# A change to a kernel

A Trainium2 kernel in raw Bass. Each change is traced through the code before it is run; then its result is given, and at the end why.

## The inputs

From the reference program:

~~~python
D_MODEL = 1024
BATCH = 1
SEQ = 256
DEPTH = 2
N_MIXERS = 2
EPS = 1e-6
LRU_WIDTH = 1280
LRU_BLOCKS = 10
LRU_BLOCK_W = LRU_WIDTH // LRU_BLOCKS
LRU_CONV = 4
LRU_C = 8.0
N_HEADS = 16
HEAD_DIM = 64
N_KV = 4
GROUP = N_HEADS // N_KV
N_BRANCH = 3
CMP_BLOCK = 32
CMP_STRIDE = 16
CMP_HIDDEN = 256
SEL_BLOCK = 64
N_SELECT = 8
WINDOW = 512
Q_BLOCK = 64
FORCED_BONUS = 1e4
NEG = -1e30
Q_COLS = N_HEADS * HEAD_DIM
KV_COLS = 2 * N_KV * HEAD_DIM
NSA_IN = Q_COLS + N_BRANCH * KV_COLS + N_BRANCH * N_HEADS
D_FF = 3072
FFN_CONV = 3
GRID_W = 64
CTX_LEN = 256
CONV_W = 512
CONV_K = 31
NA_HEADS = 8
NA_W = NA_HEADS * HEAD_DIM
NA_KH_MAX = 8
NA_KW = 16
NA_QCW = 16
NA_KCW = 32
NA_NCB = GRID_W // NA_QCW
GQA_Q_HEADS = 8
GQA_KV_HEADS = 2
GQA_Q_W = GQA_Q_HEADS * HEAD_DIM
GQA_KV_W = GQA_KV_HEADS * HEAD_DIM
Q_BLOCK_2 = 128
FFN_HIDDEN = ((8 * D_MODEL + 767) // 768) * 256
ROPE_THETA = 10000.0
NEG_2 = -1e30
IN_WIDTH = sum(IN_SPLITS)
_drawn_inputs = setup_inputs
def setup_inputs(seed=0):
    out = dict(first_inputs(seed))
    for name, value in second_inputs(seed + 1).items():
        if name != "x":
            out[name + "_2"] = value
    return out
def setup_inputs(seed=0):
    import zlib
    import numpy as np
    out = dict(_drawn_inputs(seed))
    spreads = {}
    factors = {'lru_gate_b': 3.116,
     'nsa_cmp_b1': 8.0,
     'ffn_conv_b': 3.666,
     'b_mod_2': 4.288,
     'norm1_g_2': 6.2,
     'norm2_g_2': 2.696,
     'conv_b_2': 8.0,
     'conv_ln_g_2': 6.082,
     'conv_ln_b_2': 8.0,
     'na_rpb_2': 8.0,
     'q_norm_g_2': 8.0,
     'k_norm_g_2': 8.0}
    for name, (base, spread) in spreads.items():
        noise = np.random.default_rng([zlib.crc32(name.encode()), seed]).standard_normal(out[name].shape)
        drawn = base * np.exp(spread * noise) if base else spread * noise
        out[name] = __import__('jax').numpy.asarray(drawn.astype(out[name].dtype))
    for name, factor in factors.items():
        out[name] = (out[name] * factor).astype(out[name].dtype)
    return out
~~~

## The kernel

This version passes the check below. Parts that the changes do not touch are left out, as marked.

~~~python
import itertools
import numpy as np
import concourse.bass as bass
from concourse import mybir
from contextlib import ExitStack
F32 = mybir.dt.float32
F32R = mybir.dt.float32r
ALU = mybir.AluOpType
ACT = mybir.ActivationFunctionType
AX = mybir.AxisListType.X
P = 128
D = 1024
KD = D // P
S = 256
# ... lines 15 to 22 left out
HEADS = 16
DH = 64
KV = 4
GROUP = HEADS // KV
CMP_BLOCK, CMP_STRIDE = 32, 16
NCMP = (S - CMP_BLOCK) // CMP_STRIDE + 1
CMPW = 32
HID = 256
CW = 512
KC = CW // P
# ... lines 33 to 36 left out
GRID = 64
NEG = -1e30
TILES = 32
HALF = TILES // 2
SLOTS = 4
JOB = 8
# ... lines 43 to 70 left out
def with_dots(stage, tiles):
    parts, done, jobs = [], 0, tiles // JOB
# ... lines 73 to 115 left out
MOD_FIRST, _c = {}, 0
for _name in DOTS_AT:
    MOD_FIRST[_name] = _c
    _c += len(DOTS_AT[_name])
assert _c == 48 == len(STAGE_HALVES["mod"])
LATENT_ONLY = 32
DOTS_BEFORE = list(itertools.accumulate([8 if i < LATENT_ONLY else 4 for i in range(48)], initial=0))
# ... lines 123 to 130 stand in the diff
    for _b in range(3):
        BANKS += [(f"gates{_l}{_b}", (2,) * 4), (f"branch{_l}{_b}", (2,) * 4)]
    BANKS += [(f"out{_l}", (2,) * 4), (f"mlp_in{_l}a", (HALF_A,) * 4), (f"mlp_out{_l}a", (2,) * 4),
              (f"mlp_in{_l}b", (HALF_B,) * 4), (f"mlp_out{_l}b", (2,) * 4)]
USED, _c = {}, [0] * 8
for _name, _uses in BANKS:
    USED[_name] = list(_c)
# ... lines 138 to 145 left out
    def __init__(self, base=0):
        self.base, self.k, self.per, self.n = base, 0, 0, None
    def next(self, k=1):
        if self.n is None:
            self.base += k
            return self.base
        self.k += k
        return self.n * self.per + (self.base + self.k)
# ... lines 154 to 166 left out
        for c, _ in counts:
# ... lines 168 to 181 left out
    for c, _ in counts:
        c.leave(count)
def attention_jobs(layer=None):
    if layer is None:
        return [("nsa", t, p, q) for t in range(HEADS // 2) for q in range(2) for p in range(2)]
    tiles = (0, 2) if layer == 0 else (0,)
    return [(kind, t, p, q0 + q) for kind in ("gqa", "na") for t in range(4) for q0 in tiles for q in range(2) for p in range(2)]
def head_of(kind, t, p):
    if kind == "nsa":
        return 2 * GROUP * (t // GROUP) + GROUP * p + t % GROUP
    return 2 * t + p if kind == "na" else t + 4 * p
# ... lines 193 to 201 left out
def used(v, kind, q):
    n = len(key_blocks(kind, q)) * P
    return v.rearrange("p (b k) -> p b k", b=2)[:, :, 0:n] if kind == "nsa" else v[:, 0:n].unsqueeze(1)
def used_pair(v, kind, q):
    n = len(key_blocks(kind, q)) * P
    return v.rearrange("p h (b k) -> p (h b) k", b=2)[:, :, 0:n] if kind == "nsa" else v[:, :, 0:n]
def program(nc, wstream, params_in, consts_in, rpb_in, c_in, x_in, out):
    ctx = ExitStack()
    with ctx:
        def sb(name, shape, kind=F32):
# ... lines 212 to 244 left out
        def part(at, *shape):
            n = int(np.prod(shape))
            assert at + n <= ARENA, at + n
            a = arena[:, at:at + n]
            if len(shape) == 2:
                a = a.rearrange("p (a b) -> p a b", b=shape[1])
            if len(shape) == 3:
                a = a.rearrange("p (a b c) -> p a b c", b=shape[1], c=shape[2])
            return a
        def par(name, i=0, n=1):
            return prm[:, PARAM[name] + i:PARAM[name] + i + n]
        def con(name, i, n):
            return cst[:, CONST[name] + i:CONST[name] + i + n]
        ident, rope = (con(n, 0, P) for n in ("ident", "rope"))
# ... lines 259 to 265 left out
        n_q = part(0, KD, S)
        n_kc = part(2048, 2, KV, S)
        n_k = part(4096, 2, KV // 2, S)
        n_v = part(6144, 2, 512)
        n_gate = part(7168, 2, 48)
# ... lines 271 to 278 stand in the diff
        n_c = (part(14112, D), part(15136, D))
        n_c2 = (part(2048, D), part(2048 + D, D))
        n_hv = part(13088, 2 * KV, P)
        a_u = part(0, 2 * KC, S + 2 * HALO)
        a_u3 = a_u.rearrange("p (c s) t -> p c s t", s=2)
        a_rpb = part(2304, 8 * 6, GRID)
# ... lines 285 to 294 left out
        s_p = part(17152, 4, S2)
# ... lines 296 to 307 left out
        s_max = small[:, 48:56]
        s_sum = small[:, 56:64]
        s_rec = small[:, 64:72]
# ... lines 311 to 313 left out
        head_root = small[:, 148:188]
        banks = ctx.enter_context(nc.psum_tensor("ps", [P, 8, 512], F32))
        ps = [banks[:, i, :] for i in range(8)]
# ... lines 317 to 323 stand in the diff
        weights_rounded, weights_ready, weights_used = (sem(n) for n in ("weights_rounded", "weights_ready", "weights_used"))
        pool_written = sem("pool_written")
        params_landed, x_landed, rpb_landed, ctx_landed = sem("params_landed"), sem("x_landed"), sem("rpb_landed"), sem("ctx_landed")
        acc_full = [sem(f"acc_full{b}") for b in range(8)]
        acc_free = [sem(f"acc_free{b}") for b in range(8)]
# ... lines 329 to 338 left out
        act_tile_ready = sem("act_tile_ready")
        dve_tile_ready = sem("dve_tile_ready")
        pe_aux_full, pe_aux_free = sem("pe_aux_full"), sem("pe_aux_free")
        operand_ready = sem("operand_ready")
        act_operand_ready = sem("act_operand_ready")
        score_full, score_max, prob_exp, prob_ready = (sem(n) for n in ("score_full", "score_max", "prob_exp", "prob_ready"))
        turned_full, turned_ready, o_full, o_free = (sem(n) for n in ("turned_full", "turned_ready", "o_full", "o_free"))
        dve_step, act_step, pool_step = sem("dve_step"), sem("act_step"), sem("pool_step")
        c_landed, c_ready, mod_summed, c_copied = sem("c_landed"), sem("c_ready"), sem("mod_summed"), sem("c_copied")
        rpb_ready = sem("rpb_ready")
# ... lines 349 to 352 left out
        decay_ready, pads_ready, first_done = sem("decay_ready"), sem("pads_ready"), sem("first_done")
# ... lines 354 to 375 left out
        def _(sp):
# ... lines 377 to 380 left out
            def free(v, turn):
                o = v - SLOTS
                if HALF_KIND[o] == SPLIT:
                    sp.wait_ge(weights_ready, turn * (SLOTS * HALF // JOB) + (LAST_JOB[o] + 1))
                elif HALF_KIND[o] == DIRECT:
                    sp.wait_ge(raw_used, turn * SLOTS + (PLACE[o] + 1))
                else:
                    sp.wait_ge(mod_summed, DOTS_BEFORE[PLACE[o] + 1])
# ... lines 389 to 418 left out
        def _(pool):
# ... lines 420 to 516 left out
        def _(pe):
# ... lines 518 to 522 left out
            def mm(*a, **k):
                ins = nc.tensor.matmul(*a, **k)
                if state["release"]:
                    ins.then_inc(state["release"], 1)
                state["release"], state["closing"] = state["closing"], None
                return ins
# ... lines 529 to 553 left out
            def free(stage, b, n):
                pe.wait_ge(acc_free[b], n + USED[stage][b])
# ... lines 556 to 634 left out
            def turned_group(banks, own, stage, width, after=None):
                per = JOB * P // width if width > P else KD
                for k in range(KD):
# ... lines 638 to 643 left out
                    for q, b in enumerate(own):
# ... lines 645 to 648 left out
                        if k == KD - 1:
                            ins.then_inc(acc_full[b], 1)
                job_done()
            def hidden_out(stage, chunks, src, N, ready):
                split = isinstance(src, list)
                w = None if split else raw(stage)
                for m in range(KD):
# ... lines 656 to 668 left out
                    ins.then_inc(acc_full[m % 4], 1)
                if split:
                    job_done()
            def score_pair(layer, v):
                kind, t, _, q = attention_jobs(layer)[2 * v]
                qs = slice(q * P, (q + 1) * P)
                if v >= 2:
                    pe.wait_ge(prob_exp, jobs_done.base + 2 * v - 2)
                for p in range(2):
                    rows_ = slice(DH * p, DH * p + DH)
                    bank = score_pairs[v % 2][:, p, :]
                    if kind == "nsa":
                        nk = (q + 1) * P
                        ins = mm(bank.rearrange("p (b k) -> p b k", b=2)[:, :, 0:nk], n_q[rows_, t, qs],
                                 n_k[rows_, :, t // GROUP, 0:nk], start=True, stop=True)
                    else:
                        a = 0 if q < 2 else S
                        key = a_nak[rows_, t, a:S2] if kind == "na" else a_gk[rows_, a:S2]
# ... lines 687 to 693 stand in the diff
                for v in range(pairs + 3):
                    if begun <= v < pairs:
                        score_pair(layer, v)
                    if v >= 4 and v % 2 == 0:
                        i = 2 * (v - 4)
                        kind, t, _, q = jobs[i]
# ... lines 700 to 705 stand in the diff
                        pT = n_pT if kind == "nsa" else a_pT
                        terms = []
                        for p in range(2):
                            head = head_of(kind, t, p)
                            if kind == "nsa":
                                g = head // GROUP
# ... lines 712 to 723 left out
                        for n in range(last + 1):
                            for p in range(2):
                                val, pr, first = terms[p][n]
                                ins = mm(out_banks[out_ % 2][DH * p:DH * p + DH, first * P:S], val, pr, start=n == 0, stop=n == last)
                        ins.then_inc(o_full, 1)
                    if 2 <= v < pairs + 2:
# ... lines 730 to 744 stand in the diff
            pe.wait_ge(x_summed, 1)
            mm(psO[:, 0:S], ones[:], scaled[:, 0, :], start=True, stop=True).then_inc(x_mean, 1)
            gate_w = raw("lru_gate")
            def lru_gates(a, b):
                for n in range(a, b):
                    bank = 4 + n % 4
                    free("lru_gate", bank, n // 4)
                    pe.wait_ge(acc_free[n % 4], USED["lru_in"][n % 4] + n // 4 + 1)
                    mm(acc[bank][:, 0:S], gate_w(2 * n), l_x[:, n, :], start=True, stop=True)
                    mm(acc[bank][:, S:S2], gate_w(2 * n + 1), l_x[:, n, :], start=True, stop=True).then_inc(acc_full[bank], 1)
# ... lines 755 to 762 left out
            for k in range(KL):
                pe.wait_ge(operand_ready, oper.next())
                for m in range(KD):
                    b, _ = out_bank("lru_out", m)
# ... lines 767 to 769 left out
                    if k == KL - 1:
                        ins.then_inc(acc_full[b], 1)
# ... lines 772 to 787 left out
                ins = nc.tensor.matmul(psT[:, 2 * q:2 * q + 2], rs[:, q * P:(q + 1) * P], con("ident", 0, 2), start=True, stop=True)
# ... lines 789 to 794 left out
            ins.then_inc(acc_full[2], 1)
            job_done()
            turned_group("nsa_v", (0, 1), ("nsa_v", 0), 512)
            pe.wait_ge(consts_landed, 16)
            pe.wait_ge(acc_free[2], USED["nsa_gate"][2] + 1)
            free("gate_turned", 3, 0)
            for q in range(2):
# ... lines 802 to 844 stand in the diff
            def dual(l):
                N = S2 if l == 0 else S
# ... lines 847 to 860 left out
                ins.then_inc(acc_full[0], 1)
                job_done()
                w = job(f"in{l}", 13)
                for m in range(2):
# ... lines 865 to 869 left out
                    ins.then_inc(acc_full[2 + m], 1)
                job_done()
                def turn(c):
                    src = a_gq[:, c, :] if c < 4 else a_gk
                    bank = c if c < 4 else 0
                    pe.wait_ge(acc_free[bank], USED[f"gq{l}" if c < 4 else f"gkv{l}"][bank] + 1)
# ... lines 876 to 885 left out
                def spread_key():
                    pe.wait_ge(operand_ready, oper.next())
# ... lines 888 to 951 left out
        def _(act):
            tiles, scaled_c, jobs_done, sums, tokens = (Count() for _ in range(5))
            cen = Count()
            def full(stage, b, n):
                act.wait_ge(acc_full[b], n + (USED[stage][b] + 1))
            def freed(stage, b, n):
                act.wait_ge(acc_free[b], n + (USED[stage][b] + 1))
            def go(o, i, f, **k):
                return nc.scalar.activation(o, i, f, **k)
# ... lines 961 to 969 left out
            def shifted(tiles, l, shift, slot=0, mid=None):
                for n, (k, s) in enumerate(tiles):
                    act.wait_ge(scaled_ready, scaled_c.next())
                    go(h_at[S if l else S2][0][:, k, s * S:(s + 1) * S], scaled[:, slot + n % (8 - slot), :], ACT.Identity,
                       bias=mods[:, l, shift + k, s:s + 1]).then_inc(h_rounded, 1)
# ... lines 975 to 983 left out
            def after(stage):
                return lambda k: freed(stage, *out_bank(stage, k))
            def copy(stage, b, n, o, i, func=ACT.Copy, **k):
                full(stage, b, n)
                go(o, i, func, **k).then_inc(acc_free[b], 1)
# ... lines 989 to 1008 left out
            for j in range(16):
# ... lines 1010 to 1013 left out
                if j < KL:
                    full("lru_in", j % 4, j // 4)
                    go(l_x[:, j, :], acc[j % 4][:, 0:S], ACT.Identity, scale=par("lru_cw", j * CONV_L + CONV_L - 1),
                       bias=par("lru_cb", j)).then_inc(first_tap, 1)
# ... lines 1018 to 1038 left out
            def ffn(l):
# ... lines 1040 to 1042 left out
                for k in range(KD):
# ... lines 1044 to 1046 left out
                    if l == 0:
                        if k >= 4:
                            act.wait_ge(sums_ready, sums.base + max(k - 4, 1))
# ... lines 1050 to 1052 left out
                for n, j, i in steps(act, 12, peel=1):
                    ahead(st, 4 * j, i)
                    if isinstance(n, int) and n == 0:
                        root_of(S, psO, D, (mean_ready, 2) if l else (sums_ready, sums.base))
                        if l:
                            act.wait_ge(ctx_mean, 1)
                            go(rs[:, S:S2], psT[:, 0:S], ACT.Sqrt, scale=1.0 / D, bias=eps[:]).then_inc(ctx_root, 1)
                    for e in range(2):
                        ahead(st, 4 * j + 1 + e, i)
                        freed(st, e, n)
                        act.wait_ge(acc_free[2 + e], n + USED[st][2 + e])
                        go(f_gelu[:, e, :], f_conv[:, e, :], ACT.Gelu_apprx_tanh).then_inc(act_tile_ready, 1)
# ... lines 1065 to 1068 left out
                for g in range(KD * KF1 // JOB):
# ... lines 1070 to 1072 left out
                    if l == 1 and g >= 5 and g % 3 == 2:
                        m = g // 3 - 1
                        after("ffn_out1")(m)
                        if m >= 2:
                            act.wait_ge(gained_summed, m - 1)
                        go(gained[:, m % 2, :], x[:, m, 0:S], ACT.Square, scale=par("final_g", m)).then_inc(squares_gained, 1)
                        if 1 <= m <= KD // 2:
                            act.wait_ge(ctx_gain_ready, 1)
# ... lines 1081 to 1093 stand in the diff
                        act.wait_ge(turned_full, base // 2 + u + 1)
                        if u >= 2:
                            act.wait_ge(o_full, base // 4 + (u - 2) // 2 + 1)
                        pT = n_pT if kind == "nsa" else a_pT
                        if kind == "nsa" and u == 0:
                            act.wait_ge(c_copied, 2)
                        go(used_pair(pT[:, (2 * u) % 4:(2 * u) % 4 + 2, :], kind, q), used_pair(turn_pair, kind, q), ACT.Copy).then_inc(turned_ready, 1)
                    if v < pairs:
                        kind, t, _, q = jobs[2 * v]
                        act.wait_ge(score_max, base // 2 + v + 1)
                        for p in range(2):
                            j = 2 * v + p
                            o, i = (used(w, kind, q) for w in (s_p[:, j % 4, :], score_pairs[v % 2][:, p, :]))
                            for br in range(2 if kind == "nsa" else 1):
                                c = (j % 4) * 2 + br if kind == "nsa" else (j % 4) * 2
                                factor = {"scale": head_root[:, 8 * q + 2 * t + p:8 * q + 2 * t + p + 1]} if kind == "gqa" else {}
                                ins = go(o[:, br, :], i[:, br, :], ACT.Exp, bias=s_max[:, c:c + 1], accum_out=s_sum[:, c:c + 1], **factor)
                            ins.then_inc(prob_exp, 1)
                    if v >= 5 and v % 2 == 1:
                        n = 2 * (v - 5)
                        kind, t, _, q = jobs[n]
                        out_ = (base + n) // 4
# ... lines 1116 to 1121 stand in the diff
            for g in range(8):
                ahead("nsa_q", g)
                if g == 0:
                    root_of(S, psO, D, (mean_ready, 1))
# ... lines 1126 to 1132 left out
            for g in range(4):
                ahead("nsa_v", g)
            for q in range(2):
                copy("nsa_v", q, 0, n_v[:, q, :], acc[q][:], scale=rs_token[:, 2 * q:2 * q + 1])
# ... lines 1137 to 1148 stand in the diff
                after("ffn_out1")(KD - 1)
                go(part(17152 + 2 * S, S), x[:, KD - 1, 0:S], ACT.Square)
                go(last_gained, x[:, KD - 1, 0:S], ACT.Square, scale=par("final_g", KD - 1)).then_inc(squares_ready, 1)
# ... lines 1152 to 1154 left out
                go(tok[:, 4:8], tok[:, 4:8], ACT.Sqrt, scale=1.0 / D, bias=eps[:]).then_inc(root_ready, 1)
            def dual(l):
# ... lines 1157 to 1163 left out
                for n in range(2):
                    for m in range(4):
                        if n + m:
                            ahead(f"in{l}", 4 * n + m)
                        if m >= 2:
                            e = m - 2
                            act.wait_ge(acc_free[e], USED[f"conv_in{l}"][e] + n)
# ... lines 1171 to 1173 left out
                for m in range(4):
                    ahead(f"in{l}", 8 + m)
                    if m < 2:
                        act.wait_ge(acc_free[m], USED[f"conv_in{l}"][m] + 2)
# ... lines 1178 to 1190 left out
                for m in range(4):
                    ahead(f"in{l}", 18 + m)
                    copy(f"nak{l}", m, 0, a_nak[:, m, :], acc[m][:])
                    if m == 2:
                        act.wait_ge(head_summed, l + 1)
                        go(head_root[:, 0:8 * (N // P)], head_sums[:, 0:8 * (N // P)], ACT.Sqrt, scale=1.0 / DH, bias=eps[:])
                        go(head_root[:, 32:40], head_sums[:, 32:40], ACT.Sqrt, scale=1.0 / DH, bias=eps[:]).then_inc(head_rooted, 1)
                        go(tok[:, 14:15], eps[:], ACT.Exp)
                for m in range(4):
                    ahead(f"in{l}", 22 + m)
                def nav_copies():
# ... lines 1202 to 1208 stand in the diff
                    else:
                        full(f"branch{l}{br - 1}", 3, 1)
# ... lines 1211 to 1214 left out
                for br in range(3):
# ... lines 1216 to 1231 left out
                    if br == 1:
                        for c in range(KC):
                            act.wait_ge(centred, cen.next())
                            go(a_cy[:, c, 0:N], a_cy[:, c, 0:N], ACT.Silu, scale=par("ln_g", l * KC + c),
                               bias=par("ln_b", l * KC + c)).then_inc(act_operand_ready, 1)
# ... lines 1237 to 1267 left out
        def _(dve):
            V = nc.vector
            step, roots, at, sums, aux, turn_c, jobs_done, rounded, hn, spreads = (Count() for _ in range(10))
            def link(ins):
                ins.then_inc(dve_step, 1)
                dve.wait_ge(dve_step, step.next())
            def full(stage, b, n):
                dve.wait_ge(acc_full[b], n + (USED[stage][b] + 1))
# ... lines 1276 to 1440 left out
            def ffn(l):
# ... lines 1442 to 1444 left out
                for n, j, i in steps(dve, 12, (step, 2 * CONV_F + 2), (at, 2), peel=1):
                    if l and isinstance(n, int) and n == 1:
                        dve.wait_ge(ctx_root, 1)
                        V.reciprocal(rs[:, S:S2], rs[:, S:S2]).then_inc(ctx_root_ready, 1)
                    for e in range(2):
                        if isinstance(n, int) and n + e == 0:
                            dve.wait_ge(root_ready, roots.next())
                            V.reciprocal(rs[:, 0:S], rs[:, 0:S]).then_inc(root_inverted, 1)
# ... lines 1453 to 1467 left out
                    for e in range(2):
                        full(st, 2 + e, n)
                        V.tensor_tensor(acc[2 + e][:, 0:S], acc[2 + e][:, 0:S], rs[:, 0:S], ALU.mult).then_inc(dve_step, 1)
                        ahead(st, 4 * j + 2 + e, i)
                        dve.wait_ge(dve_step, step.next())
# ... lines 1473 to 1532 stand in the diff
                if g:
                    ahead("nsa_q", g)
                full("nsa_q", g % 4, g // 4)
                V.scalar_tensor_tensor(out=n_q[:, g, :], in0=acc[g % 4][:, 0:S], scalar=DH ** -0.5, in1=rs[:, 0:S], op0=ALU.mult,
# ... lines 1537 to 1545 left out
            for kv in range(2):
                dve.wait_ge(acc_free[2 * kv + 1], USED["nsa_kv"][2 * kv + 1] + 1)
# ... lines 1548 to 1553 left out
                ins.then_inc(operand_ready, 1)
# ... lines 1555 to 1557 left out
                if kv == 1:
                    ahead("nsa_gate", 0)
                    full("nsa_gate", 2, 0)
                    V.tensor_tensor(acc[2][0:48, 0:S], acc[2][0:48, 0:S], rs[0:48, 0:S], ALU.mult).then_inc(gate_scaled, 1)
                    for g in range(4):
# ... lines 1563 to 1594 stand in the diff
                link(V.tensor_tensor(s_cr, s_cr, n_gate[:, q, 0:HEADS], ALU.mult))
                link(V.tensor_tensor(sc3, sc3, s_cr.unsqueeze(2).broadcast_to([P, HEADS, NCMP]), ALU.mult))
# ... lines 1597 to 1606 stand in the diff
                for m in range(KD):
                    out_jobs(stage, chunks, m)
                    dots(stage, m, m_c)
# ... lines 1610 to 1620 left out
            def both_roots():
# ... lines 1622 to 1624 left out
                V.tensor_tensor(tok[:, 4:8], tok[:, 8:12], psT[:, 4:8], ALU.mult).then_inc(second_mean, 1)
# ... lines 1626 to 1629 left out
            def dual(l):
# ... lines 1631 to 1645 left out
                V.tensor_tensor(a_rpb, a_rpb, con("na_mask", 0, GRID).unsqueeze(1).broadcast_to([P, 48, GRID]), ALU.add).then_inc(rpb_ready, 1)
# ... lines 1647 to 1818 left out
def pairs(w, half, width=2 * P):
# ... lines 1820 to 1825 left out
        for part in parts:
# ... lines 1827 to 1840 left out
    kv = w[:, D:D + 1536].reshape(D, 3, 2, KV * DH)
# ... lines 1842 to 1846 left out
    put("cmp", *[tiles_of(a["nsa_cmp_w1"][0, i]) for i in range(2)])
    put("nsa_out", tiles_of(a["nsa_w_out"][0].reshape(HEADS, DH, D)[order].reshape(D, D)))
# ... lines 1849 to 1876 left out
    for name, key in (("lru_g", "lru_norm_g"), ("nsa_g", "nsa_norm_g"), ("ffn_g", "ffn_norm_g"), ("final_g", "final_norm_g"),
                      ("norm1", "norm1_g_2"), ("norm2", "norm2_g_2"), ("final2", "final_g_2"), ("lru_cb", "lru_conv_b"),
                      ("gate_b", "lru_gate_b"), ("a_param", "lru_a_param"), ("ffn_cb", "ffn_conv_b"), ("cmp_b1", "nsa_cmp_b1"),
                      ("b_mod", "b_mod_2"), ("conv_b", "conv_b_2"), ("ln_g", "conv_ln_g_2"), ("ln_b", "conv_ln_b_2")):
        put(name, col(a[key]))
    for name, key in (("lru_cw", "lru_conv_w"), ("ffn_cw", "ffn_conv_w"), ("conv_w", "conv_w_2")):
        put(name, taps(a[key]))
    put("cmp_pos", a["nsa_cmp_pos"][0].reshape(2, HALF, P).transpose(2, 0, 1))
    for name, key in (("q_g", "q_norm_g_2"), ("k_g", "k_norm_g_2")):
        put(name, np.concatenate([a[key].T, a[key].T], axis=0))
# ... lines 1887 to 1899 left out
    both = np.concatenate([a["x"][0].T.reshape(KD, P, S), a["ctx_2"][0].T.reshape(KD, P, S)], axis=2)
# ... lines 1901 to 1915 left out
~~~

## The check

Each version is built for the chip and then run in the instruction-level simulator with its race detector on. The run must end, and the outputs must be finite and agree with the reference within bounds. A version can fail by a data race, a semaphore race, a deadlock, NaN or inf, wrong values, a read of memory that it has not written, or a refusal by the build. The simulator fills memory that was never written with NaN and refuses most reads of bytes that still belong to an earlier tile.

## Change 1, to the kernel above

~~~diff
--- before.py
+++ after.py
@@ -123,8 +123,8 @@
 assert _c == 48 == len(STAGE_HALVES["mod"])
 BANKS = [("lru_in", (5,) * 4), ("lru_gate", (0, 0, 0, 0, 3, 3, 2, 2)), ("lru_out", (1,) * 8),
          ("ffn_in0", (12,) * 4), ("ffn_out0", (2,) * 4), ("nsa_q", (2,) * 4), ("nsa_kv", (2,) * 4),
-         ("nsa_gate", (0, 0, 1, 0)), ("nsa_v", (1, 1, 0, 0)), ("gate_turned", (0, 0, 0, 1)), ("cmp", (1,) * 4),
-         ("cmp2", (1, 1, 0, 0)), ("nsa_out", (2,) * 4), ("ffn_in1", (12,) * 4), ("ffn_out1", (2,) * 4)]
+         ("nsa_gate", (0, 0, 1, 0)), ("nsa_v", (1, 1, 0, 0)), ("gate_turned", (0, 0, 0, 1)), ("cmp", (2, 2, 0, 0)),
+         ("cmp2", (0, 0, 0, 0, 0, 0, 1, 1)), ("nsa_out", (2,) * 4), ("ffn_in1", (12,) * 4), ("ffn_out1", (2,) * 4)]
 for _l in range(DEPTH):
     BANKS += [(f"conv_in{_l}", (2,) * 4), (f"gq{_l}", (1,) * 4), (f"gkv{_l}", (1, 0, 1, 1)),
               (f"naq{_l}", (1,) * 4), (f"nak{_l}", (1,) * 4), (f"nav{_l}", (1, 1, 0, 0, 0, 0, 1, 1))]
@@ -271,8 +271,8 @@
         n_gate_rows = part(5120, S)
         n_blk = part(7264, 32, KV * NCMP)
         n_hid = part(9184, 4, KV * CMPW)
-        n_ck = part(9696, 1, KV * NCMP)
-        n_cv = part(9760, KV, DH)
+        n_ck = part(9696, KV * NCMP)
+        n_cs = part(16672, 2, HEADS * NCMP)
         n_vz = part(10016, HEADS, DH)
         n_pc = part(11040, 2, HEADS * CMPW)
         n_pcT = part(12064, 2, KV, P)
@@ -317,7 +317,7 @@
         acc, psS, psT, psO = ps, ps[4:6], ps[6], ps[7]
         head_turns, head_sums, key_factor = (ps[4], ps[5]), ps[6], ps[3]
         score_pairs, turn_pair, out_banks = (banks[:, 4:6, :], banks[:, 2:4, :]), banks[:, 6:8, :], (ps[0], ps[1])
-        cmp_banks = (psS, (psT, psO))
+        cmp_scores = [ps[q][:, 0:HEADS * NCMP] for q in range(2)]
         nav_banks = (0, 1, 6, 7)
         landed = [sem(f"landed{s}") for s in range(SLOTS)]
         raw_used = sem("raw_used")
@@ -687,7 +687,7 @@
                         qq = (a_naq if kind == "na" else a_gq)[rows_, t, qs]
                         ins = mm(bank[:, 0:S2 - a], qq, key, start=True, stop=True)
                 ins.then_inc(score_full, 1)
-            def softmax(layer=None, begun=0):
+            def softmax(layer=None, begun=0, after={}):
                 jobs = attention_jobs(layer)
                 pairs = len(jobs) // 2
                 base = jobs_done.base
@@ -700,6 +700,8 @@
                         out_ = (base + i) // 4
                         if out_ >= 2:
                             pe.wait_ge(o_free, out_ - 1)
+                        if layer is None and i == 0:
+                            pe.wait_ge(pe_aux_free, 2)
                         if layer is not None and i < 8:
                             pe.wait_ge(acc_free[out_ % 2], USED[f"nav{layer}"][out_ % 2] + 1)
                         pe.wait_ge(turned_ready, (base + i) // 2 + 2)
@@ -730,15 +732,17 @@
                         u = v - 2
                         kind, t, _, q = jobs[2 * u]
                         pe.wait_ge(prob_ready, base + 2 * u + 2)
-                        if layer is not None and u == 0:
-                            for b in nav_banks[2:]:
-                                pe.wait_ge(acc_free[b], USED[f"nav{layer}"][b] + 1)
+                        if u == 0:
+                            for b in (6, 7):
+                                pe.wait_ge(acc_free[b], USED["cmp2" if layer is None else f"nav{layer}"][b] + 1)
                         if u >= 1:
                             pe.wait_ge(turned_ready, base // 2 + u)
                         for p in range(2):
                             for b in turned_blocks(kind, q):
                                 ins = nc.tensor.transpose(turn_pair[:, p, b * P:(b + 1) * P], s_p[:, (2 * u + p) % 4, b * P:(b + 1) * P], ident)
                         ins.then_inc(turned_full, 1)
+                    if v in after:
+                        after[v]()
                 jobs_done.base += len(jobs)
             pe.wait_ge(ones_ready, 1)
             squares.next(KD)
@@ -802,43 +806,48 @@
                 ins = nc.tensor.transpose(acc[3][:, q * 48:(q + 1) * 48], n_gate_rows[0:48, q * P:(q + 1) * P], ident[0:48, 0:48])
             ins.then_inc(acc_full[3], 1)
             w = raw("cmp")
-            for kv in range(2):
-                pe.wait_ge(operand_ready, oper.next())
-                for m in range(2):
-                    free("cmp", 2 * kv + m, 0)
-                    for jj in range(HALF):
-                        ins = mm(acc[2 * kv + m][:, 0:KV * NCMP], w((2 * kv + m) * HALF + jj), n_blk[:, kv * HALF + jj, :], start=jj == 0, stop=jj == HALF - 1)
-                    ins.then_inc(acc_full[2 * kv + m], 1)
+            def cmp_hidden(kv, m):
+                free("cmp", m, kv)
+                for jj in range(HALF):
+                    ins = mm(acc[m][:, 0:KV * NCMP], w((2 * kv + m) * HALF + jj), n_blk[:, kv * HALF + jj, :], start=jj == 0, stop=jj == HALF - 1)
+                ins.then_inc(acc_full[m], 1)
+            pe.wait_ge(operand_ready, oper.next())
+            cmp_hidden(0, 0)
+            pe.wait_ge(mod_summed, DOTS_BEFORE[MOD_FIRST["nsa_out"]])
+            score_pair(None, 0)
+            cmp_hidden(0, 1)
+            pe.wait_ge(acc_free[3], USED["gate_turned"][3] + 1)
+            score_pair(None, 1)
+            pe.wait_ge(operand_ready, oper.next())
+            cmp_hidden(1, 0)
+            free("cmp2", 6, 0)
             for m in range(2):
                 pe.wait_ge(acc_free[m], USED["cmp"][m] + 1)
-            free("cmp2", 0, 0)
             for m in range(2):
-                ins = mm(acc[0][:, 0:KV * NCMP], par("w2k", m * P, P), n_hid[:, m, :].rearrange("p (g c) -> p g c", c=CMPW)[:, :, 0:NCMP],
+                ins = mm(acc[6][:, 0:KV * NCMP], par("w2k", m * P, P), n_hid[:, m, :].rearrange("p (g c) -> p g c", c=CMPW)[:, :, 0:NCMP],
                          start=m == 0, stop=m == 1)
-            ins.then_inc(acc_full[0], 1)
+            ins.then_inc(acc_full[6], 1)
+            cmp_hidden(1, 1)
+            pe.wait_ge(acc_free[6], USED["cmp2"][6] + 1)
+            for q in range(2):
+                pe.wait_ge(acc_free[q], USED["cmp"][q] + 2)
+                for t in range(HEADS // 2):
+                    ins = mm(cmp_scores[q][:, t * 2 * NCMP:(t + 1) * 2 * NCMP], n_q[:, t, q * P:(q + 1) * P],
+                             n_ck[:, t // GROUP * 2 * NCMP:(t // GROUP + 1) * 2 * NCMP], start=True, stop=True)
+                ins.then_inc(pe_aux_full, 1)
             pe.wait_ge(operand_ready, oper.next())
-            free("cmp2", 1, 0)
+            free("cmp2", 7, 0)
             for g in range(KV):
                 for m in range(2):
-                    ins = mm(acc[1][:, g * DH:(g + 1) * DH], n_hv[:, m * KV + g, :], par("w2v", m * DH, DH), start=m == 0, stop=m == 1)
-            ins.then_inc(acc_full[1], 1)
-            pe.wait_ge(acc_free[0], USED["cmp2"][0] + 1)
-            pe.wait_ge(acc_free[1], USED["cmp2"][1] + 1)
-            for q in range(2):
-                for n in range(HEADS):
-                    t, p = n // 2, n % 2
-                    g = head_of("nsa", t, p) // GROUP
-                    r_ = slice(DH * p, DH * p + DH)
-                    ins = mm(cmp_banks[q][p][:, t * NCMP:(t + 1) * NCMP], n_q[r_, t, q * P:(q + 1) * P], n_ck[r_, 0, g * NCMP:(g + 1) * NCMP],
-                             start=True, stop=True)
-                ins.then_inc(pe_aux_full, 1)
-            pe.wait_ge(operand_ready, oper.next(2))
-            for q in range(2):
-                for g in range(KV):
-                    ins = nc.tensor.transpose((psT, psO)[q][:, g * P:(g + 1) * P], n_pc[:, q, g * P:(g + 1) * P], ident)
-                ins.then_inc(pe_aux_full, 1)
-            pe.wait_ge(pe_aux_free, 2)
-            softmax()
+                    ins = mm(acc[7][:, g * DH:(g + 1) * DH], n_hv[:, m * KV + g, :], par("w2v", m * DH, DH), start=m == 0, stop=m == 1)
+            ins.then_inc(acc_full[7], 1)
+            def cmp_turns():
+                pe.wait_ge(operand_ready, oper.next(2))
+                for q in range(2):
+                    for g in range(KV):
+                        ins = nc.tensor.transpose(ps[q][:, g * P:(g + 1) * P], n_pc[:, q, g * P:(g + 1) * P], ident)
+                    ins.then_inc(pe_aux_full, 1)
+            softmax(begun=2, after={2: cmp_turns})
             pe.wait_ge(o_free, jobs_done.base // 4)
             hidden_out("nsa_out", KD, n_q, S, lambda k: None)
             ffn(1)
@@ -1081,13 +1090,11 @@
                             for k in (2 * (m - 1), 2 * (m - 1) + 1):
                                 act.wait_ge(ctx_scaled, k + 1)
                                 go(ctx_t[:, k % 2, :], ctx_t[:, k % 2, :], ACT.Identity, scale=gn[:, 0, 1, k:k + 1], bias=mods[:, 0, k, 1:2]).then_inc(ctx_full, 1)
-            def softmax(layer=None, begun=None):
+            def softmax(layer, after):
                 jobs = attention_jobs(layer)
                 pairs = len(jobs) // 2
                 base = jobs_done.base
                 for v in range(pairs + 4):
-                    if v == 2 and begun:
-                        begun()
                     if 2 <= v < pairs + 2:
                         u = v - 2
                         kind, t, _, q = jobs[2 * u]
@@ -1116,6 +1123,8 @@
                         act.wait_ge(o_full, out_ + 1)
                         o = {"nsa": n_q, "na": a_naq, "gqa": a_gq}[kind]
                         go(o[:, t, q * P:(q + 2) * P], out_banks[out_ % 2][:, 0:S], ACT.Copy).then_inc(o_free, 1)
+                    if v in after:
+                        after[v]()
                 jobs_done.base += len(jobs)
             ffn(0)
             scaled_hi("ffn_out0", KD - 1, lambda k: par("nsa_g", k))
@@ -1137,12 +1146,12 @@
             copy("gate_turned", 3, 0, n_gate.rearrange("p q h -> p (q h)"), acc[3][:, 0:96])
             act.wait_ge(pads_ready, 1)
             for i in range(4):
-                copy("cmp", i, 0, n_hid[:, i, :].rearrange("p (g c) -> p g c", c=CMPW)[:, :, 0:NCMP],
-                     acc[i][:, 0:KV * NCMP].rearrange("p (g c) -> p g c", c=NCMP), func=ACT.Gelu_apprx_tanh, bias=par("cmp_b1", i))
-            for q in range(2):
+                copy("cmp", i % 2, i // 2, n_hid[:, i, :].rearrange("p (g c) -> p g c", c=CMPW)[:, :, 0:NCMP],
+                     acc[i % 2][:, 0:KV * NCMP].rearrange("p (g c) -> p g c", c=NCMP), func=ACT.Gelu_apprx_tanh, bias=par("cmp_b1", i))
+            def cmp_exp(q):
                 act.wait_ge(dve_tile_ready, tiles.next())
-                go(s_p[:, q, 0:HEADS * NCMP], s_p[:, q, 0:HEADS * NCMP], ACT.Exp).then_inc(act_tile_ready, 1)
-            softmax()
+                go(n_cs[:, q, :], n_cs[:, q, :], ACT.Exp).then_inc(act_tile_ready, 1)
+            softmax(None, {q: lambda q=q: cmp_exp(q) for q in range(2)})
             ffn(1)
             def both_squares():
                 go(tok[:, 12:13], eps[:], ACT.Sqrt)
@@ -1202,7 +1211,7 @@
                     for m in (2, 3, 0, 1):
                         copy(f"nav{l}", nav_banks[m], 0, a_nav[:, m, :], acc[nav_banks[m]][:])
                     act.wait_ge(conv_done, KC * (l + 1))
-                softmax(l, begun=nav_copies)
+                softmax(l, {1: nav_copies})
                 def branch_round(br):
                     if br == 0:
                         act.wait_ge(o_free, jobs_done.base // 4)
@@ -1473,60 +1482,66 @@
                         dve.wait_ge(act_tile_ready, at.next())
                         product(f"ffn{l}", n, e, f_prod[:, e, :], f_gelu[:, e, :], acc[2 + e][:, 0:S])
                 residual(f"ffn_out{l}", KF1, gain=None if l else lambda k: par("nsa_g", k))
-            def softmax(layer=None):
-                jobs = attention_jobs(layer)
-                pairs = len(jobs) // 2
-                base = jobs_done.base
-                for v in range(pairs + 1):
+            def score_top(layer, v):
+                jobs, base = attention_jobs(layer), jobs_done.base
+                kind, t, _, q = jobs[2 * v]
+                if kind == "na" and jobs[2 * v - 1][0] != "na":
+                    dve.wait_ge(rpb_ready, layer + 1)
+                dve.wait_ge(score_full, base // 2 + v + 1)
+                if kind == "nsa":
+                    nk = (q + 1) * P
+                    c = con("causal", q * S, nk).unsqueeze(1).broadcast_to([P, 2, nk])
+                    for p in range(2):
+                        slope = float(np.float32(2.0 ** (-8.0 * (head_of(kind, t, p) + 1) / HEADS)))
+                        sc = used(score_pairs[v % 2][:, p, :], kind, q)
+                        ins = V.scalar_tensor_tensor(out=sc, in0=c, scalar=slope, in1=sc, op0=ALU.mult, op1=ALU.add)
+                    link(ins)
+                if kind == "na" and q < 2:
+                    for p in range(2):
+                        head = 2 * t + p
+                        bias = a_rpb[:, head * 6 + 2 - 2 * q:head * 6 + 6 - 2 * q, :].rearrange("p a b -> p (a b)")
+                        sc = score_pairs[v % 2][:, p, 0:S]
+                        ins = V.tensor_tensor(sc, sc, bias, ALU.add)
+                    link(ins)
+                i = (v % 2) * 4
+                top = s_max[:, i:i + 4] if kind == "nsa" else s_max[:, i:i + 4:2]
+                ins = V.tensor_reduce(top, used_pair(score_pairs[v % 2], kind, q), AX, ALU.max, negate=True)
+                if kind == "gqa":
+                    link(ins)
+                    ins = V.tensor_tensor(top, top, head_root[:, 8 * q + 2 * t:8 * q + 2 * t + 2], ALU.mult)
+                ins.then_inc(score_max, 1)
+            def score_scale(layer, v):
+                kind, t, _, q = attention_jobs(layer)[2 * v]
+                i = (v % 2) * 4
+                dve.wait_ge(prob_exp, jobs_done.base + 2 * v + 2)
+                r_ = s_rec[:, i:i + 4] if kind == "nsa" else s_rec[:, i:i + 4:2]
+                link(V.reciprocal(r_, s_sum[:, i:i + 4] if kind == "nsa" else s_sum[:, i:i + 4:2]))
+                if kind == "nsa":
+                    g = n_gate[:, q, HEADS:3 * HEADS].rearrange("p (b h) -> p h b", b=2)[:, head_of(kind, t, 0):head_of(kind, t, 1) + 1:GROUP, :]
+                    r2 = r_.rearrange("p (h b) -> p h b", b=2)
+                    link(V.tensor_tensor(r2, r2, g, ALU.mult))
+                for p in range(2):
+                    o = used(s_p[:, (2 * v + p) % 4, :], kind, q)
+                    for br in range(2 if kind == "nsa" else 1):
+                        c = i + 2 * p + br
+                        ins = V.tensor_scalar(o[:, br, :], o[:, br, :], s_rec[:, c:c + 1], None, ALU.mult)
+                    ins.then_inc(prob_ready, 1)
+            def softmax(layer=None, begun=0, after={}):
+                pairs = len(attention_jobs(layer)) // 2
+                for v in range(begun, pairs + 1):
                     if v < pairs:
-                        kind, t, _, q = jobs[2 * v]
-                        if kind == "na" and jobs[2 * v - 1][0] != "na":
-                            dve.wait_ge(rpb_ready, layer + 1)
-                        dve.wait_ge(score_full, base // 2 + v + 1)
-                        if kind == "nsa":
-                            nk = (q + 1) * P
-                            c = con("causal", q * S, nk).unsqueeze(1).broadcast_to([P, 2, nk])
-                            for p in range(2):
-                                slope = float(np.float32(2.0 ** (-8.0 * (head_of(kind, t, p) + 1) / HEADS)))
-                                sc = used(score_pairs[v % 2][:, p, :], kind, q)
-                                ins = V.scalar_tensor_tensor(out=sc, in0=c, scalar=slope, in1=sc, op0=ALU.mult, op1=ALU.add)
-                            link(ins)
-                        if kind == "na" and q < 2:
-                            for p in range(2):
-                                head = 2 * t + p
-                                bias = a_rpb[:, head * 6 + 2 - 2 * q:head * 6 + 6 - 2 * q, :].rearrange("p a b -> p (a b)")
-                                sc = score_pairs[v % 2][:, p, 0:S]
-                                ins = V.tensor_tensor(sc, sc, bias, ALU.add)
-                            link(ins)
-                        i = (v % 2) * 4
-                        top = s_max[:, i:i + 4] if kind == "nsa" else s_max[:, i:i + 4:2]
-                        ins = V.tensor_reduce(top, used_pair(score_pairs[v % 2], kind, q), AX, ALU.max, negate=True)
-                        if kind == "gqa":
-                            link(ins)
-                            ins = V.tensor_tensor(top, top, head_root[:, 8 * q + 2 * t:8 * q + 2 * t + 2], ALU.mult)
-                        ins.then_inc(score_max, 1)
+                        score_top(layer, v)
                     if v >= 1:
-                        kind, t, _, q = jobs[2 * v - 2]
-                        i = ((v - 1) % 2) * 4
-                        dve.wait_ge(prob_exp, base + 2 * v)
-                        r_ = s_rec[:, i:i + 4] if kind == "nsa" else s_rec[:, i:i + 4:2]
-                        link(V.reciprocal(r_, s_sum[:, i:i + 4] if kind == "nsa" else s_sum[:, i:i + 4:2]))
-                        if kind == "nsa":
-                            g = n_gate[:, q, HEADS:3 * HEADS].rearrange("p (b h) -> p h b", b=2)[:, head_of(kind, t, 0):head_of(kind, t, 1) + 1:GROUP, :]
-                            r2 = r_.rearrange("p (h b) -> p h b", b=2)
-                            link(V.tensor_tensor(r2, r2, g, ALU.mult))
-                        for p in range(2):
-                            o = used(s_p[:, (2 * v - 2 + p) % 4, :], kind, q)
-                            for br in range(2 if kind == "nsa" else 1):
-                                c = i + 2 * p + br
-                                ins = V.tensor_scalar(o[:, br, :], o[:, br, :], s_rec[:, c:c + 1], None, ALU.mult)
-                            ins.then_inc(prob_ready, 1)
-                jobs_done.base += len(jobs)
+                        score_scale(layer, v - 1)
+                    if v in after:
+                        after[v]()
+                jobs_done.base += 2 * pairs
             ffn(0)
             ahead("nsa_q", 0)
             dve.wait_ge(consts_landed, 16)
             link(V.memset(n_hid, 0.0))
             link(V.memset(n_pc, 0.0))
+            link(V.memset(n_ck, 0.0))
             V.memset(n_vz, 0.0).then_inc(pads_ready, 1)
             inverse(S)
             for g in range(8):
@@ -1563,32 +1578,34 @@
                         ahead("nsa_v", g)
             for g in DOTS_AT["cmp"]:
                 dots("cmp", g, n_c)
+            score_top(None, 0)
+            score_top(None, 1)
+            full("cmp2", 6, 0)
+            for p in range(2):
+                rows_ = slice(p * DH, (p + 1) * DH)
+                key, own = [v.rearrange("p (u e n) -> p u e n", e=2, n=NCMP)[:, :, p, :] for v in (n_ck[rows_, :], acc[6][rows_, 0:KV * NCMP])]
+                ins = V.tensor_copy(key, own)
+            ins.then_inc(acc_free[6], 1)
             for m in range(2):
-                dve.wait_ge(acc_free[2 + m], USED["cmp"][2 + m] + 1)
+                dve.wait_ge(acc_free[m], USED["cmp"][m] + 2)
                 for g in range(KV):
                     ins = V.tensor_copy(n_hv[:, m * KV + g, :].rearrange("p (r c) -> p r c", c=CMPW),
                                         n_hid[:, 2 + m, g * CMPW:(g + 1) * CMPW].unsqueeze(1).broadcast_to([P, 4, CMPW]))
             ins.then_inc(operand_ready, 1)
-            full("cmp2", 0, 0)
-            V.tensor_copy(n_ck[:, 0, :], acc[0][:, 0:KV * NCMP]).then_inc(acc_free[0], 1)
-            full("cmp2", 1, 0)
-            dve.wait_ge(pads_ready, 1)
-            vz = n_vz.rearrange("p (g r) d -> p g r d", r=GROUP)
-            for r in range(GROUP):
-                rows_ = slice(r * CMPW, (r + 1) * CMPW)
-                ins = V.tensor_copy(vz[rows_, :, r, :], acc[1][rows_, 0:KV * DH].rearrange("p (g d) -> p g d", d=DH))
-            ins.then_inc(acc_free[1], 1)
             W = HEADS * NCMP
-            for q in range(2):
-                sc = s_p[:, q, 0:W]
+            def cmp_top(q):
+                sc = n_cs[:, q, :]
                 sc3 = sc.rearrange("p (h c) -> p h c", c=NCMP)
                 dve.wait_ge(pe_aux_full, aux.next())
                 for p in range(2):
-                    by_half = [v.rearrange("p (u e n) -> p u e n", e=2, n=GROUP * NCMP)[:, :, p, :] for v in (sc, con("cmp_bias", q * W, W))]
-                    ins = V.tensor_tensor(by_half[0], cmp_banks[q][p][:, 0:W // 2].rearrange("p (u n) -> p u n", n=GROUP * NCMP), by_half[1], ALU.add)
+                    own = cmp_scores[q].rearrange("p (u t e n) -> p u t e n", t=GROUP, e=2, n=NCMP)[:, :, :, p, :]
+                    by_half = [v.rearrange("p (u e t n) -> p u e t n", e=2, t=GROUP, n=NCMP)[:, :, p, :, :] for v in (sc, con("cmp_bias", q * W, W))]
+                    ins = V.tensor_tensor(by_half[0], own, by_half[1], ALU.add)
                 link(ins)
                 link(V.tensor_reduce(s_cm, sc3, AX, ALU.max))
                 V.tensor_tensor(sc3, sc3, s_cm.unsqueeze(2).broadcast_to([P, HEADS, NCMP]), ALU.subtract).then_inc(dve_tile_ready, 1)
+            def cmp_scale(q):
+                sc3 = n_cs[:, q, :].rearrange("p (h c) -> p h c", c=NCMP)
                 dve.wait_ge(act_tile_ready, at.next())
                 link(V.reduce_sum(s_cs, sc3, AX))
                 link(V.reciprocal(s_cr, s_cs))
@@ -1597,10 +1614,25 @@
                 V.tensor_tensor(n_pc[:, q, :].rearrange("p (h c) -> p h c", c=CMPW)[:, :, 0:NCMP], sc3,
                                 con("cmp_mask", q * NCMP, NCMP).unsqueeze(1).broadcast_to([P, HEADS, NCMP]), ALU.mult).then_inc(operand_ready, 1)
                 dve.wait_ge(operand_ready, KL + 3 + q + 1)
-            for q in range(2):
-                dve.wait_ge(pe_aux_full, aux.next())
-                V.tensor_copy(n_pcT[:, q, :, :].rearrange("p g k -> p (g k)"), (psT, psO)[q][:]).then_inc(pe_aux_free, 1)
-            softmax()
+            def cmp_values():
+                full("cmp2", 7, 0)
+                dve.wait_ge(pads_ready, 1)
+                vz = n_vz.rearrange("p (g r) d -> p g r d", r=GROUP)
+                for r in range(GROUP):
+                    rows_ = slice(r * CMPW, (r + 1) * CMPW)
+                    ins = V.tensor_copy(vz[rows_, :, r, :], acc[7][rows_, 0:KV * DH].rearrange("p (g d) -> p g d", d=DH))
+                ins.then_inc(acc_free[7], 1)
+            def cmp_turned():
+                for q in range(2):
+                    dve.wait_ge(pe_aux_full, aux.next())
+                    V.tensor_copy(n_pcT[:, q, :, :].rearrange("p g k -> p (g k)"), ps[q][:]).then_inc(pe_aux_free, 1)
+            cmp_top(0)
+            score_scale(None, 0)
+            cmp_scale(0)
+            cmp_top(1)
+            cmp_values()
+            cmp_scale(1)
+            softmax(begun=2, after={2: cmp_turned})
             residual("nsa_out", run="ffn_in1", gain=lambda k: par("ffn_g", KD + k))
             ffn(1)
             def dual_residual(stage, l, gate, N, chunks):
~~~

### Trace

**Step 1. Hunks in order.**
- BANKS: `cmp` becomes (2,2,0,0) and `cmp2` moves to banks 6 and 7.
- Buffers: `n_ck` becomes [P,60] at 9696, `n_cv` goes, and `n_cs` [P,2,240] is new at 16672.
- `cmp_banks` becomes `cmp_scores` on ps[0] and ps[1].
- PE `softmax` gains `after`, a `pe_aux_free` wait and a bank 6/7 wait for NSA.
- PE compression: score pairs 0 and 1 are issued among the cmp matmuls; keys use one full-row matmul per `t`; n_pc transposes move into softmax v=2, on banks 0 and 1.
- ACT: cmp copies use banks 0 and 1; the cmp exps run after v=0 and v=1; `nav_copies` moves to the end of v=1.
- DVE: softmax splits into `score_top` and `score_scale`; `n_ck` gets a memset; the compression pieces are reordered.

**Step 2. Bank counts.** PE calls `cmp_hidden` as (0,0), (0,1), (1,0), (1,1). `free("cmp", m, kv)` waits USED+0 or USED+1. ACT copies i=0..3 as (bank i%2, use i//2), writing `n_hid[:, i]` with i=2kv+m, and each increments `acc_free[i%2]`. That is two uses on each of banks 0 and 1, and none on 2 and 3. `cmp2` has one PE increment and one DVE increment each on 6 and 7. The tuple matches.

**Step 3. Space.** NCMP=15, so `n_cs` takes 480 columns, 16672 to 17152, ending where `s_p` starts. `n_c` ends at 15136+1024=16160. `n_ck` occupies 9696 to 9756, below `n_vz` at 10016. Neither touches a printed live neighbour. Other views of the arena (such as `n_pT`) are in left-out lines.

**Step 4. Is the block-diagonal key right?** For NSA, `head_of`//GROUP equals 2(t//4)+p. Columns `t//GROUP*30` to +30 hold e=0 and e=1. DVE copies rows 64p to 64p+63 only for e=p; the memset zeros the rest, and `link` orders it. Output column (t,e,n) is therefore head (t,p=e). `own` is viewed as (u t e n) with e=p, giving [2,4,15]; the destination (u e t n) gives the same [2,4,15] at head 8u+4p+t. Both agree. The operands are one PSUM and one SBUF input, which is legal.

**Step 5. Are the early score banks free?** Pair 0 goes to banks 4 and 5, behind `mod_summed >= DOTS_BEFORE[MOD_FIRST["nsa_out"]]`. Pair 1 goes to banks 2 and 3: PE waited `acc_free[2] >= USED["nsa_gate"][2] + 1` earlier, and bank 3 waits gate_turned+1. `n_q` and `n_k` come out of nsa_q and nsa_kv banks; reuse of those banks by nsa_v, nsa_gate and gate_turned already waited on their frees. The bodies that write `n_k` are left out.

**Step 6. Banks 6 and 7.** Did readers of psT and psO finish? psT held the rs_token columns, which feed the ACT nsa_v copies; cmp_hidden(0,0) waits for bank 0's nsa_v free. psO's root feeds the still earlier nsa_q. Softmax u=0 waits `acc_free[6]` and `[7]` at cmp2+1, so DVE has read both banks before the transposes. Closed.

**Step 7. Banks 0 and 1.** The scores wait `USED["cmp"][q] + 2`, after ACT's last cmp reads. `cmp_turns` waits for both n_pc operands; `cmp_scale(1)` follows `cmp_top(1)`, so the score reads are over. The first output matmul at v=4, i=0 waits `pe_aux_free` 2, covering both copies to `n_pcT`. Bank 1 is first used at v=6, later still.

**Step 8. Wait chain by hand.** DVE: tops 0 and 1, key copy, n_hv, cmp_top(0), score_scale(0), cmp_scale(0), cmp_top(1), cmp_values, cmp_scale(1), then v=2.
- Tops need score_full 1 and 2, which PE issues before w2k.
- The key copy needs acc_full[6]; PE issues cmp_hidden(1,1) next and then waits acc_free[6].
- score_scale(0) needs prob_exp 2, which ACT v=0 supplies after score_max 1. cmp_exp(0) then needs cmp_top(0), already past.
- cmp_scale(1) needs cmp_exp(1), after ACT's pair-1 exp on score_max 2.
- PE v=2 issues score_pair(2) on prob_exp 2, then waits prob_ready 2 and cmp_values, transposes, then runs cmp_turns.
- DVE v=2: top(2) on score_full 3, scale(1) on prob_exp 4, then cmp_turned on aux 3 and 4.
- ACT v=2 waits turned_full 1.

No cycle exists among these. Operand order stays kv0, kv1, n_hv, q0, q1, agreeing with `KL + 3 + q + 1`.

**Step 9. Buffer reuse.** `s_p` slots 0 and 1 are rewritten at ACT v=2 after turned_full 1. `s_max[0:4]` is rewritten by top(2), after prob_exp 2 through score_pair(2). `s_sum` at v=2 follows score_max 3, which DVE issues after score_scale(0)'s linked reciprocal. `s_cm` and `s_cr` are reused only after cmp_scale(0), which ends in its operand wait. n_gate is read after prob_exp 2, behind ACT's gate copy. At a middle trip v=8, top(8) and scale(7) are as before; last, v=16 runs only scale(15), with all pairs scaled once.

**Step 10. Can the mod_summed wait starve the weight stream?** PE waits after consuming one cmp half (16 tiles) while three remain. DVE's cmp dots precede score_top and need only landed weights. If a cmp dot half sat four or more places after the second cmp half, its slot chain would need that half released, and PE would be stuck. `DOTS_AT` and the rest of `with_dots` are left out, so the placement cannot be shown; no printed line establishes the cycle.

**Step 11. Zeroing groups.** Each score matmul is single with `start=True` on disjoint columns. w2k accumulates alone in bank 6; w2v finishes each g before the next in bank 7. The PSUM page's warning concerns interleaved accumulation groups in the Trainium skill; none is interleaved here.

**Step 12. Dual layers.** `after={1: nav_copies}` runs between the v=1 and v=2 bodies, the old position. The bank wait for b in (6, 7) equals `nav_banks[2:]`. DVE `base += 2 * pairs` equals len(jobs).

**Step 13. Weighing.** Nothing printed fails. The riskiest new access is the n_pc transposes into ps[0] and ps[1], closed by `pe.wait_ge(operand_ready, oper.next(2))` and, for the reuse after, by `pe.wait_ge(pe_aux_free, 2)`. The residual risks are a deadlock at the mod_summed wait and a hidden tenant of 16672. The forecast is a pass.

Verdict before the run: it passes the check (chance of passing: 77 in 100).

### Result

The version passed the check. It also gave the right result on a Trainium2 chip.

## Why change 1 passed

A near version failed with a data race:

~~~text
PsumBankConflict: PSUM bank conflict (core 0): DVE READ(ps) and the earlier PE WRITE(ps) both use PSUM bank 0, partitions 0-31, and nothing orders them: the earlier instruction is PE instruction #2864 and engine DVE is only synchronized with PE instructions through #2856.
Prior Instruction I-3902 :  PE Matmult out=[dt.float32@ps_set+450:[[4096, 128], [1, 30]]] in=[dt.float32@arena_set+9726:[[19200, 128], [1, 30]], dt.float32@arena_set+1920:[[19200, 128], [1, 128]]] start_tensor_calc=True stop_tensor_calc=True tile_size=(128, 128) tile_position=(0, 0)  update:S[pe_aux_full]++1
[cut]
~~~

From that version to this one:

~~~diff
--- before.py
+++ after.py
@@ -318,5 +318,5 @@
         head_turns, head_sums, key_factor = (ps[4], ps[5]), ps[6], ps[3]
         score_pairs, turn_pair, out_banks = (banks[:, 4:6, :], banks[:, 2:4, :]), banks[:, 6:8, :], (ps[0], ps[1])
-        cmp_scores = [ps[0][:, q * HEADS * NCMP:(q + 1) * HEADS * NCMP] for q in range(2)]
+        cmp_scores = [ps[q][:, 0:HEADS * NCMP] for q in range(2)]
         nav_banks = (0, 1, 6, 7)
         landed = [sem(f"landed{s}") for s in range(SLOTS)]
@@ -830,6 +830,6 @@
             cmp_hidden(1, 1)
             pe.wait_ge(acc_free[6], USED["cmp2"][6] + 1)
-            pe.wait_ge(acc_free[0], USED["cmp"][0] + 2)
             for q in range(2):
+                pe.wait_ge(acc_free[q], USED["cmp"][q] + 2)
                 for t in range(HEADS // 2):
                     ins = mm(cmp_scores[q][:, t * 2 * NCMP:(t + 1) * 2 * NCMP], n_q[:, t, q * P:(q + 1) * P],
@@ -844,5 +844,4 @@
             def cmp_turns():
                 pe.wait_ge(operand_ready, oper.next(2))
-                pe.wait_ge(acc_free[1], USED["cmp"][1] + 2)
                 for q in range(2):
                     for g in range(KV):
~~~

The easiest place to break is the hand-over of the two compression score groups from PE to DVE. For each `q`, PE writes eight matmuls of 30 columns and increments `pe_aux_full` on the last. DVE's `cmp_top(0)` starts on the first increment, while nothing makes PE wait for that read before it writes `q` = 1.

The line that keeps this right is `cmp_scores = [ps[q][:, 0:HEADS * NCMP] for q in range(2)]`: DVE reads bank 0 while PE writes bank 1. Because the first write to bank 1 after the `cmp` groups comes earlier here, `pe.wait_ge(acc_free[q], USED["cmp"][q] + 2)` now stands inside the loop, before each bank is overwritten.

The near version put both groups in `ps[0]`, at columns 0 and 240. Its message names a PE write at `ps_set+450`, which is 240 + 7 × 30, the last matmul of `q` = 1. DVE was synchronised only through #2856, eight before #2864, so likely only with the end of `q` = 0. The DVE read is likely `cmp_top(0)`.

The columns are disjoint; the rule, from the message and the PSUM page alike, goes by bank and 32-partition quadrant. The later transposes into both banks wait for both `n_pc` operands, hence for both score reads.

The trace in hindsight. The forecast was right. Steps 7 and 8 decided it: they follow the bank frees, the operand waits and the order of `cmp_top` and `cmp_scale`.

The closest risk was not asked about: PE writing the scores of `q` = 1 while DVE reads those of `q` = 0. Step 1 notes the two banks, but no step says the split is what separates that pair. Step 13 names the later transposes instead, which are soundly closed.

The pass settles, for the runs made, the possible deadlock at the `mod_summed` wait in step 10 and the hidden tenant of 16672 in steps 3 and 13. Steps 3, 5 and 10 rested partly on left-out lines.

To carry over. When one engine fills several result groups and signals after each, check that the group being read and the group still being written lie in different PSUM banks or quadrants; disjoint columns of one bank do not separate them.
